# Two-layer conditioned transformer: gated linear attention, forgetting attention, convolutional feed-forward

A Trainium2 kernel in Tile, and a series of changes to it. Each change is traced through the code, then its result is given.

The kernel runs 256 tokens of width 2048 through a gated linear attention mixer, a forgetting attention mixer and two feed-forward blocks with a short convolution, each modulated by columns computed from `c`. The large matrix products run in `stream_a` and `stream_b`, which take weights from the eight "w" slots of `ring`, split them into high and low parts, and accumulate in four PSUM banks of `psA`. Activations and operands share twelve 8 KiB slots of tag "s8" in the pool `big`, and small work is placed in the queue `side`, to be emitted between matmuls. `last_product` forms the final down projection in token layout as two column halves, adds the residual, and normalizes with sums of squares kept in `ssq`. Waits between engines come from the recorded tile accesses, while `tc.issue_after` adds only an order of issue.

## The inputs

The reference program's inputs, by name, type and shape:

~~~text
x: float32 [1, 256, 2048]
c: float32 [1, 2048]
w_mod: float32 [2, 2048, 12288]
b_mod: float32 [2, 12288]
norm_mix: float32 [2, 2048]
norm_ffn: float32 [2, 2048]
gla_w_in: float32 [1, 2048, 6160]
gla_w_gate: float32 [1, 16, 1024]
gla_b_gate: float32 [1, 1024]
gla_norm: float32 [1, 2048]
gla_w_out: float32 [1, 2048, 2048]
fox_w_in: float32 [1, 2048, 8208]
fox_b_f: float32 [1, 16]
fox_q_norm: float32 [1, 128]
fox_k_norm: float32 [1, 128]
fox_w_out: float32 [1, 2048, 2048]
ffn_w_up: float32 [2, 2048, 11264]
ffn_conv_w: float32 [2, 3, 11264]
ffn_conv_b: float32 [2, 11264]
ffn_w_down: float32 [2, 5632, 2048]
norm_final: float32 [2048]
~~~

## The kernel

This version passes the check below. Parts that the changes do not touch are left out, as marked.

~~~python
from collections import deque
from contextlib import ExitStack
import concourse.bass as bass
import concourse.tile as tile
from concourse import mybir
from concourse.masks import make_identity
from concourse._compat import with_exitstack
F32 = mybir.dt.float32
F32R = mybir.dt.float32r
BF16 = mybir.dt.bfloat16
I32 = mybir.dt.int32
AF = mybir.ActivationFunctionType
ALU = mybir.AluOpType
AX = mybir.AxisListType
PSUM = bass.MemoryType.PSUM
P = 128
D = 2048
T = 256
TT = T // P
KT = D // P
DFF = 5632
FT = DFF // P
EPS = 1e-6
RANK = 16
CH = 64
GH = 4
FH = 16
SECT = {"sh_m": 0, "sc_m": 1, "g_m": 2, "sh_f": 3, "sc_f": 4, "g_f": 5}
RING = 8
LOOK = 6
AHEAD = 3
WIDE = 4
SLOAD = 100
STAGE = 3
NEAR = 25
FREE = 0
PEND = 3
BLOCKS = (4, 5, 7)
HEAD = 4
STARTS = (0, 4, 9, 16)
ORDERS = (("q", "k", "v0", "v1", "r0", "r1", "a"),) * 2 + (("q", "a", "k", "v0", "v1", "r0", "r1"),)
KEEP = (3, 11, 6, 4)
FIRST = (6, 0)
SLOW = 0.0
TAIL = 3
SB = 4
LAG = 3
REST = 2
T2 = 5
T1 = 4
PS = (6, 2)
GP0 = 1.3
GP1 = 1.2
NTS = 4
DEFER = True
N5 = 8
MARKS = (4, 9, 16)
BUMP = 1.5
EASE = (4, 5)
EARLY = 3
BG0, BG1 = 1.1, 1.1
N1, N2, N3, N4 = 22, 151, 150, 154
LATE = -3.0
WAIT = 6
FP = (1.0, 1.2)
CONV_PACE = 0.7
ORDERED = ("v",)
NBIG = 12
FILL = (0, 7)
FIRST_ORDER = (0, 2, 1)
GATE_AT = 7
TURNS = (0, 2, 1, 3, 4, 6, 5, 7)
HELD = (16, 48)
WCOLS = 1024 + 64
# ... lines 75 to 83 left out
):
    nc = tc.nc
    const = ctx.enter_context(tc.tile_pool(name="const", bufs=1))
    ring = ctx.enter_context(tc.tile_pool(name="ring", bufs=RING))
    big = ctx.enter_context(tc.tile_pool(name="big", bufs=NBIG))
    accp = ctx.enter_context(tc.tile_pool(name="accp", bufs=2))
    split = ctx.enter_context(tc.tile_pool(name="split", bufs=AHEAD + 1))
    tmp = ctx.enter_context(tc.tile_pool(name="tmp", bufs=2))
    dram = ctx.enter_context(tc.tile_pool(name="dram", bufs=1, space=bass.MemoryType.DRAM))
    psA = ctx.enter_context(tc.tile_pool(name="psA", bufs=PS[0], space=PSUM))
    psM = ctx.enter_context(tc.tile_pool(name="psM", bufs=PS[1], space=PSUM)) if PS[1] else psA
# ... lines 95 to 99 left out
    def bigt(shape, s="big"):
        return big.tile(shape, F32, tag="s8", name=nm(s))
    def ringt(shape, s="w"):
        return ring.tile(shape, F32, tag="w", name=nm(s))
    def t2(s="t2"):
        return tmp.tile([P, 512], F32, tag="t2", bufs=T2, name=nm(s))
    def t23(s="t2"):
        return t2(s).rearrange("p (j t) -> p j t", j=2)
    def t1(s="t1"):
        return tmp.tile([P, T], F32, tag="t1", bufs=T1, name=nm(s))
    def split_pair(n_, moving):
        o1, o2 = (0, 0) if moving else HELD
        hi = split.tile([P, WCOLS], F32R, tag="wh", name=nm("wh"))[:, o1:o1 + n_]
        lo = split.tile([P, WCOLS], F32R, tag="wl", name=nm("wl"))[:, o2:o2 + n_]
        return hi, lo
    def split_w(src, moving, after=None):
        n_ = src.shape[-1]
        hi, lo = split_pair(n_, moving)
# ... lines 118 to 127 left out
    def misc():
        return psM.tile([P, 512], F32, tag="m" if PS[1] else "a", name=nm("pm"))
    ident = const.tile([P, P], F32, name="ident")
    make_identity(nc, ident)
    spare = const.tile([48, FH], F32, name="spare")
    nc.vector.memset(spare, 0.0)
    ones = const.tile([P, P], F32, name="ones")
    nc.vector.memset(ones, 1.0)
    one = ones[:, 0:1]
    onesD = const.tile([P, P], F32, name="onesD")
    nc.vector.memset(onesD, 1.0 / D)
    fill = const.tile([P, 512], BF16, name="fill")
    nc.vector.memset(fill, 1.0)
    epsc = const.tile([P, 1], F32, name="epsc")
    nc.vector.memset(epsc, EPS)
    quad = const.tile([P, P], F32, name="quad")
# ... lines 144 to 146 left out
    tri = const.tile([P, P], F32, name="tri")
    nc.gpsimd.affine_select(out=tri, in_=ones, pattern=[[1, P]], compare_op=ALU.is_ge,
                            fill=0.0, base=0, channel_multiplier=-1)
    mgla = const.tile([P, P], F32, name="mgla")
    nc.vector.tensor_scalar_mul(mgla, tri, 1.0 / 16.0)
    nc.vector.memset(mgla[0:CH, CH:P], 0.0)
    crow = ringt([P, P], "crow")
    nc.sync.dma_start(out=crow[:KT, :], in_=c.rearrange("b (r p) -> (b r) p", p=P))
    rows = ringt([P, P], "rows")
    r0 = {}
    n = 0
    for key, src, cnt_r in (
        ("nmix", norm_mix.rearrange("l (r p) -> (l r) p", p=P), 2 * KT),
        ("nffn", norm_ffn.rearrange("l (r p) -> (l r) p", p=P), 2 * KT),
        ("nfin", norm_final.rearrange("(r p) -> r p", p=P), KT),
        ("gnorm", gla_norm.rearrange("l (r p) -> (l r) p", p=P), KT),
        ("qn", fox_q_norm, 1),
# ... lines 164 to 171 left out
    craw = const.tile([P, KT], F32, name="craw")
    nc.vector.tensor_copy(out=craw, in_=pcv[:, :KT])
    vec = const.tile([P, P], F32, name="vec")
    cT = const.tile([P, KT], F32, name="cT")
    cth = const.tile([P, KT], F32, name="cth")
    cz = bigt([P, KT, 32], "cz")
    nc.vector.memset(cz, 0.0)
    nc.scalar.activation(cth, craw, AF.Tanh, scale=0.5)
    nc.vector.scalar_tensor_tensor(out=cth, in0=cth, scalar=1.0, in1=craw, op0=ALU.add, op1=ALU.mult)
    nc.vector.tensor_scalar_mul(cT, cth, 0.5)
    nc.vector.tensor_copy(out=cz[:, :, 0:1], in_=cT.rearrange("p (k o) -> p k o", o=1))
    gnm = vec[:, r0["gnorm"]:r0["gnorm"] + KT]
    qgain = vec[:, r0["qn"]:r0["qn"] + 1]
    kgain = vec[:, r0["kn"]:r0["kn"] + 1]
    nfin = vec[:, r0["nfin"]:r0["nfin"] + KT]
    bm = const.tile([P, 192], F32, name="bm")
    brows = []
# ... lines 189 to 191 left out
    def turn_rows():
        pv = misc()
        nc.tensor.transpose(pv[:, :nrows], rows[:nrows, :], ident[:nrows, :nrows])
        nc.vector.tensor_copy(out=vec[:, :nrows], in_=pv[:, :nrows])
        nc.vector.tensor_scalar_mul(vec[:, r0["qn"]:r0["qn"] + 1], vec[:, r0["qn"]:r0["qn"] + 1], float(P) ** -0.5)
        pb = misc()
        for hh in range(2):
# ... lines 199 to 201 left out
    cw = const.tile([P, 8, R88], F32, name="cw")
    def load_conv():
        cr = ringt([P, 8, P], "crow")
        nc.sync.dma_start(out=cr[:R88, 0:6, :], in_=ffn_conv_w.rearrange("l t (r p) -> r (l t) p", p=P))
        nc.sync.dma_start(out=cr[:R88, 6:8, :], in_=ffn_conv_b.rearrange("l (r p) -> r l p", p=P))
        def turn(j0):
            def f():
                pc = misc()
                with tc.issue_after(order["mm"]):
                    for j in range(4):
                        nc.tensor.transpose(pc[:, j * R88:(j + 1) * R88], cr[:R88, j0 + j, :], ident[:R88, :R88])
                nc.vector.tensor_copy(out=cw[:, j0:j0 + 4, :], in_=pc[:, :4 * R88].rearrange("p (j r) -> p j r", j=4))
            return f
        side.extend([lambda: None] * 9 + [turn(0), lambda: None, turn(4)])
    bfc = const.tile([FH, 1], F32, name="bfc")
    mod = const.tile([P, 12, KT], F32, name="mod")
    bg = deque()
    deferred = []
    resting = deque()
    startup = {"last": None, "left": SLOAD}
    def sync_load(out, in_):
        with ExitStack() as es:
            if startup["left"] > 0 and startup["last"] is not None:
                startup["left"] -= 1
                es.enter_context(tc.issue_after(startup["last"]))
            startup["last"] = nc.sync.dma_start(out=out, in_=in_).ins
    def mod_tasks(l, key, f0=0, fn=D, wide=False, defer=False, turn=False):
        s = SECT[key]
        width = fn // -(-fn // 1024)
        per = 1
        while 2 * per * width <= (2048 if wide else 1024):
            per *= 2
        def chunk(c0, kt, st):
            def load():
                st[kt] = bigt([P, per, width], "wm") if wide else ringt([P, per, width], "wm")
                src = w_mod[l, kt * P:(kt + per) * P, s * D + c0:s * D + c0 + width]
                sync_load(st[kt], src.rearrange("(k p) m -> p k m", p=P))
            def f():
                wt = st.pop(kt)
                last = kt + per == KT
                for j in range(per):
                    k = kt + j
                    col = cT[:, k:k + 1]
                    if k == 0:
                        st["a"] = accp.tile([P, 1024], F32, tag="acc", name=nm("acc"))[:, :width]
                        nc.vector.tensor_scalar(out=st["a"], in0=wt[:, j, :], scalar1=col, scalar2=None, op0=ALU.mult)
                    else:
                        nc.vector.scalar_tensor_tensor(out=st["a"], in0=wt[:, j, :], scalar=col, in1=st["a"],
                                                       op0=ALU.mult, op1=ALU.add)
                if last and defer:
                    deferred.append(finish)
                elif last:
                    if not turn:
                        st["r"] = tmp.tile([P, 32], F32, tag="red32", name=nm("red"))
                        for q0 in range(0, width, 512):
                            qn = min(512, width - q0)
                            tq = t2("mt")[:, :qn]
                            nc.vector.transpose(out=tq, in_=st["a"][:, q0:q0 + qn])
                            nc.vector.tensor_reduce(out=st["r"][:, q0 // 32:(q0 + qn) // 32], in_=tq
                                                    .rearrange("p (j k) -> p j k", k=32), axis=AX.X, op=ALU.add)
                    resting.append([1 if turn and wide else REST, finish])
            def finish():
                m0, mn = c0 // P, width // P
                if defer:
                    pt = psA.tile([P, 512], F32, tag="a", name=nm("pt"))
# ... lines 267 to 270 left out
                elif turn:
                    red = tmp.tile([P, 8], F32, tag="red", name=nm("red"))
# ... lines 273 to 275 left out
                for q0 in range(0, mn if turn else 0, 4):
# ... lines 277 to 282 left out
                    for m in range(min(4, mn - q0)):
                        blk = pt[:, m * P:(m + 1) * P]
                        nc.scalar.activation(blk, blk, AF.Copy, accum_out=red[:, q0 + m:q0 + m + 1])
                dst = mod[:, l * 6 + s, m0:m0 + mn]
                b0 = l * 96 + s * KT + m0
                if defer:
                    return lambda: into(dst, red, m0, mn, b0)
                into(dst, red if turn else pt, m0, mn, b0)
            def into(dst, red, m0, mn, b0):
                if defer or turn:
                    nc.vector.tensor_tensor(out=dst, in0=red[:, :mn], in1=bm[:, b0:b0 + mn], op=ALU.add)
                else:
                    pt = red
# ... lines 296 to 359 left out
    def drain_side():
        while side:
            side.popleft()()
    def set_pace(n_halves):
        pace["bg"] = (len(bg) + len(pending)) / float(n_halves)
        pace["acc"] = 0.0
    def rsqrt(dst, src, scale, nn):
        v = tmp.tile([P, 16], F32, tag="rs_v", name=nm("rv"))
        t = tmp.tile([P, 16], F32, tag="rs_t", name=nm("rt"))
        v, t = v[:, :nn], t[:, :nn]
        nc.vector.tensor_scalar(out=v, in0=src, scalar1=0.5 * scale, scalar2=0.5 * EPS, op0=ALU.mult, op1=ALU.add)
        q = dst
        nc.vector.tensor_scalar(out=q.bitcast(I32), in0=v.bitcast(I32), scalar1=1, scalar2=None,
                                op0=ALU.logical_shift_right)
        nc.vector.tensor_scalar(out=q.bitcast(I32), in0=q.bitcast(I32), scalar1=-1.0,
                                scalar2=float(0x5F3759DF - 0x00400000), op0=ALU.mult, op1=ALU.add)
        for i in range(3):
            nc.gpsimd.tensor_tensor(out=t, in0=v, in1=q, op=ALU.mult)
            nc.gpsimd.tensor_tensor(out=t, in0=t, in1=q, op=ALU.mult)
            nc.gpsimd.tensor_scalar(out=t, in0=t, scalar1=-1.0, scalar2=1.5, op0=ALU.mult, op1=ALU.add)
            nc.gpsimd.tensor_tensor(out=q, in0=t, in1=q, op=ALU.mult)
    def bcast_cols(cols, sign=1.0):
        pb = misc()
        for i, col in enumerate(cols):
            dg = tmp.tile([P, P], F32, tag="dg", name=nm("dg"))
# ... lines 385 to 388 left out
    xT = const.tile([P, KT, T], F32, name="xT")
    def fetch_x():
        xs = [bigt([P, D], "xtok") for _ in range(TT)]
        for tt in range(TT):
            nc.sync.dma_start(out=xs[tt], in_=x[0, tt * P:(tt + 1) * P, :])
        return xs
    def load_x(xs, between):
        for m in range(0, KT, 2):
            px = misc()
            for j in range(2):
                for tt in range(TT):
                    order["x"] = nc.tensor.transpose(px[:, j * T + tt * P:j * T + (tt + 1) * P],
                                                     xs[tt][:, (m + j) * P:(m + j + 1) * P], ident).ins
            nc.scalar.copy(out=xT[:, m:m + 2, :], in_=px.rearrange("p (j t) -> p j t", j=2))
            stat(m)
        half_sum()
        with tc.issue_after(between()):
            token_sum(ss["t"][:, 0, :], True, True)
    ss = {}
    def stat(m, end=False):
        if m == 0:
            ss["t"] = tmp.tile([P, 2, T], F32, tag="ss", bufs=1, name=nm("ss"))
            nc.scalar.activation(ss["t"], xT[:, 0:2, :], AF.Square)
            return
        sq = t23("sq")
        order["a"] = nc.scalar.activation(sq, xT[:, m:m + 2, :], AF.Square).ins
        if end and m == KT // 2:
            warm = tmp.tile([P, 1], F32, tag="warm", bufs=1, name=nm("warm"))
            nc.scalar.activation(warm, sq[:, 0, 0:1], AF.Abs_reciprocal_sqrt, bias=epsc)
        nc.vector.tensor_tensor(out=ss["t"], in0=ss["t"], in1=sq, op=ALU.add)
    def last_stat(m):
        sq = t2("sq")[:, :T]
        order["a"] = nc.scalar.activation(sq, xT[:, m, :], AF.Square).ins
        if m in (KT - 6, KT - 3):
            ss["q"] = sq
        elif m == KT - 1:
            with tc.issue_after(order["m"]):
                token_sum(ss["t"][:, 0, :], True, False)
                token_sum(ss["q"], False, False)
                token_sum(sq, False, True)
        else:
            more(sq)
    def more(sq):
        order["g"] = nc.vector.tensor_tensor(out=ss["t"][:, 0, :], in0=ss["t"][:, 0, :], in1=sq, op=ALU.add).ins
    def half_sum():
        nc.vector.tensor_tensor(out=ss["t"][:, 0, :], in0=ss["t"][:, 0, :], in1=ss["t"][:, 1, :], op=ALU.add)
    def token_sum(sq, first, last):
        if first:
            ss["p"] = misc()
        order["s"] = nc.tensor.matmul(ss["p"][:, :T], onesD, sq, start=first, stop=last, skip_group_check=True).ins
    def table_root(q, src, scale):
        v = tmp.tile([P, 16], F32, tag="rs_v", name=nm("rv"))[:, :4]
        t = tmp.tile([P, 16], F32, tag="rs_t", name=nm("rt"))[:, :4]
        nc.gpsimd.tensor_scalar(out=v, in0=src, scalar1=scale, scalar2=EPS, op0=ALU.mult, op1=ALU.add)
        def rest():
            with tc.issue_after(order["c"]):
                nc.scalar.activation(q, v, AF.Abs_reciprocal_sqrt)
            nc.gpsimd.tensor_tensor(out=t, in0=v, in1=q, op=ALU.mult)
            nc.gpsimd.tensor_tensor(out=t, in0=t, in1=q, op=ALU.mult)
            nc.gpsimd.tensor_scalar(out=t, in0=t, scalar1=-0.5, scalar2=1.5, op0=ALU.mult, op1=ALU.add)
            nc.gpsimd.tensor_tensor(out=q, in0=t, in1=q, op=ALU.mult)
        return rest
    def token_rstd(q, n_):
        root_step(q, ss["p"][:, :n_], t1("ra")[:, :n_])
    def root_step(q, src, t):
        order["r"] = nc.scalar.activation(q, src, AF.Abs_reciprocal_sqrt, bias=epsc).ins
        refine(q, src, t)
    def refine(q, src, t):
        nc.vector.scalar_tensor_tensor(out=t, in0=src, scalar=EPS, in1=q, op0=ALU.add, op1=ALU.mult)
        nc.vector.scalar_tensor_tensor(out=t, in0=t, scalar=-0.5, in1=q, op0=ALU.mult, op1=ALU.mult)
        return nc.vector.scalar_tensor_tensor(out=q, in0=t, scalar=1.5, in1=q, op0=ALU.add, op1=ALU.mult).ins
    def lazy(make, nk, ahead, block=None):
        made = []
        def get(k, ahead=ahead):
            top = nk - 1 if block is None else min(b for b in (*block, nk) if b > k) - 1
            while len(made) <= min(k + ahead, top):
                made.append(make(len(made)))
            return made[k]
        return get
    def make_h(l, kind):
        rb = tmp.tile([P, T + 48], F32, tag="rb", bufs=1, name=nm("rb"))[:, :T]
# ... lines 470 to 474 left out
        def first_part(m, on_act):
# ... lines 476 to 479 left out
            if on_act:
                return nc.scalar.activation(hi, t, AF.Identity, scale=sc, bias=sh).ins, ins
            with tc.issue_after(ins):
                return nc.vector.tensor_scalar(out=hi, in0=t, scalar1=sc, scalar2=sh, op0=ALU.mult, op1=ALU.add).ins
        def begin():
            st["t"] = big.tile([P, 2, 4, T], F32R, tag="s8", name=nm("h"))
# ... lines 486 to 488 left out
            order["u"] = order["v"]
            src_p = ss["p"][:, :T]
            with tc.issue_after(cast):
                root = nc.scalar.activation(rb, src_p, AF.Abs_reciprocal_sqrt, bias=epsc).ins
            with tc.issue_after(order["u"]):
                edge = first_part(0, False)
            with tc.issue_after(root):
                cast = nc.scalar.copy(out=hi[:, 512:], in_=src[:, 512:]).ins
            with tc.issue_after(edge):
                with tc.issue_after(cast):
# ... lines 499 to 514 left out
        def make(m):
            if m % 4 == 0 and (m or not lead):
                st["t"] = big.tile([P, 2, 4, T], F32R, tag="s8", name=nm("h"))
# ... lines 518 to 574 left out
    def raw_operand(tiles, nk):
        st = {}
        def make(k):
            if k % 4 == 0:
                st["t"] = big.tile([P, 2, 4, T], F32R, tag="s8", name=nm("op"))
# ... lines 580 to 645 left out
    def banks():
        return [psA.tile([P, 2, T], F32, tag="a", name=nm("pa")) for _ in range(4)]
    def preload(ps, base):
        if base is not None:
            for b in range(4):
                nc.scalar.copy(out=ps[b], in_=base[:, b, :])
    def stream_a(kts, cols, rhs, done=None, base=None):
        ps = banks()
        held = []
# ... lines 655 to 727 left out
    def lead_parts(a, b):
        return (a, 0), (a, 2), (b, 0), (a, 1), (b, 2), (b, 1)
    def stream_b(kts, c0, lhs, base=None, extra=None, done=None):
        ps = [b.rearrange("p j t -> p (j t)") for b in banks()]
        preload(ps, base)
# ... lines 733 to 789 left out
    def narrow(kts, c0, nn, lhs):
# ... lines 791 to 800 left out
        return pa
    def residual(l, key, m0):
        def done(i, ps):
            pair, j, m = i // 2, i % 2, m0 + i
            nc.vector.scalar_tensor_tensor(out=xT[:, m, :], in0=ps[pair][:, j, :], scalar=modcol(l, key, m),
                                           in1=xT[:, m, :], op0=ALU.mult, op1=ALU.add)
            if m >= KT - 6:
                last_stat(m)
            elif j == 1:
                stat(m0 + 2 * pair, m0 > 0)
                if m == KT - 7:
                    half_sum()
                    more(ss["q"])
# ... lines 814 to 819 left out
    ALL = list(range(KT))
    def log_sigmoid(dst, z, e, bias=None):
        nc.scalar.activation(e, z, AF.Abs)
        nc.scalar.activation(e, e, AF.Exp, scale=-1.0)
        nc.scalar.activation(e, e, AF.Ln, bias=1.0)
        nc.vector.scalar_tensor_tensor(out=dst, in0=z, scalar=0.0, in1=e, op0=ALU.min, op1=ALU.subtract)
    def gla(l, h):
# ... lines 827 to 835 left out
        def fold(key, ps):
            if key == "a":
                if key not in parts:
                    parts[key] = tmp.tile([RANK + 1, 3 * P], F32, tag="k1", bufs=1, name="aT")
# ... lines 840 to 860 left out
    def gla_rest(l, kts, pieces, piece, fold, parts):
# ... lines 862 to 869 left out
        le = bigt([P, TT, 1024], "le")
        def gate_z(tt, hf):
            def f():
                pz = misc()
                nc.tensor.matmul(pz, aT[:, tt * P:(tt + 1) * P], wg[:, hf * 512:(hf + 1) * 512],
                                 start=True, stop=True)
                nc.scalar.copy(out=la[:, tt, hf * 512:(hf + 1) * 512], in_=pz)
# ... lines 877 to 893 left out
            def f():
                pb = misc()
                pb3 = pb.rearrange("p (j t) -> p j t", j=2)
                for j in range(2):
                    for tt in range(TT):
                        nc.tensor.matmul(pb3[:, j, tt * P:(tt + 1) * P], la[:, tt, (f0 + j) * P:(f0 + j + 1) * P],
                                         mgla, start=True, stop=True)
                nc.scalar.activation(eb[:, f0:f0 + 2, :], pb3, AF.Exp)
                nc.scalar.activation(enb[:, f0:f0 + 2, :], pb3, AF.Exp, scale=-1.0)
                bs = t23("bs")
                nc.scalar.copy(out=bs, in_=pb3)
                for j in range(2):
                    b3 = bs[:, j, :192].rearrange("p (n c) -> p n c", c=CH)
                    e3 = ee[:, f0 + j, :].rearrange("p (n c) -> p n c", c=CH)
                    nc.vector.tensor_tensor(out=e3, in0=b3[:, :, CH - 1:CH].to_broadcast([P, 3, CH]), in1=b3,
                                            op=ALU.subtract)
                nc.scalar.activation(ee[:, f0:f0 + 2, :], ee[:, f0:f0 + 2, :], AF.Exp)
# ... lines 911 to 926 left out
            def f():
                fs = slice(f0, f0 + 4)
                nc.vector.scalar_tensor_tensor(out=qd[:, fs, :], in0=qd[:, fs, :], scalar=1.0 / 16.0,
                                               in1=eb[:, fs, :], op0=ALU.mult, op1=ALU.mult)
                dec1 = eb[:, fs, 127:128].to_broadcast([P, 4, CH])
                dec2 = eb[:, fs, 191:192].to_broadcast([P, 4, CH])
                nc.vector.tensor_tensor(out=q23[:, fs, 0:64], in0=qd[:, fs, 128:192], in1=dec1, op=ALU.mult)
                nc.vector.tensor_tensor(out=q23[:, fs, 64:128], in0=qd[:, fs, 192:256], in1=dec2, op=ALU.mult)
                nc.vector.tensor_tensor(out=q23[:, fs, 128:192], in0=q23[:, fs, 64:128], in1=dec1, op=ALU.mult)
# ... lines 936 to 941 left out
            def f():
                fs = slice(f0, f0 + 4)
                nc.vector.tensor_tensor(out=kend[:, fs, :], in0=kinv[:, fs, :192], in1=ee[:, fs, :], op=ALU.mult)
                nc.vector.tensor_tensor(out=kinv[:, fs, :], in0=kinv[:, fs, :], in1=enb[:, fs, :], op=ALU.mult)
# ... lines 946 to 948 left out
        pvar = tmp.tile([P, 8], F32, tag="pvar", bufs=1, name="pvar")
        grs = tmp.tile([P, 8], F32, tag="grs", bufs=1, name="grs")
# ... lines 951 to 958 left out
            def f():
                pace["acc"] += 0.4
                pa_ = misc()
                for m_ in range(4):
                    for n_ in range(m_, 4):
                        col = n_ * CH if m_ < 2 else 256 + (n_ - 2) * CH
                        row = (m_ % 2) * CH
                        src = kinv if n_ == m_ else kend
                        qs = qside(n_, m_)
                        for j in range(2):
                            fi = 2 * hd + j
                            nc.tensor.matmul(pa_[row:row + CH, col:col + CH], src[:, fi, m_ * CH:(m_ + 1) * CH],
                                             qs(fi), start=(j == 0), stop=(j == 1))
                at = t2("at")
                nc.gpsimd.memset(at[CH:P, 0:CH], 0.0)
                nc.gpsimd.memset(at[CH:P, 256:256 + CH], 0.0)
                nc.scalar.copy(out=at[0:CH, 0:384], in_=pa_[0:CH, 0:384])
                nc.vector.tensor_copy(out=at[CH:P, CH:256], in_=pa_[CH:P, CH:256])
                nc.vector.tensor_copy(out=at[CH:P, 320:384], in_=pa_[CH:P, 320:384])
                dv = at.rearrange("p (j t) -> p j t", j=2)[:, :, 0:P]
                nc.gpsimd.affine_select(out=dv, in_=dv, pattern=[[0, 2], [1, P]], compare_op=ALU.is_ge,
                                        fill=0.0, base=0, channel_multiplier=-1)
                ats[hd] = at
            return f
        def apply(hd):
            def f():
                pace["acc"] += 0.9
                at = ats[hd]
                sqs = []
                for b in range(2):
                    po = misc().rearrange("p (j t) -> p j t", j=2)
                    for j in range(2):
                        fi = hd * 4 + b * 2 + j
                        nc.tensor.matmul(po[:, j, :], vtile(0, fi), at[:, 0:256],
                                         start=True, stop=False)
                        nc.tensor.matmul(po[:, j, P:T], vtile(1, fi), at[:, 256:384],
                                         start=False, stop=True)
                    sq = t23("gsq")
                    sqs.append(sq)
                    nc.scalar.activation(sq, po, AF.Square)
                    m0 = hd * 4 + b * 2
                    for m in (m0, m0 + 1):
                        nc.scalar.activation(oT[m // 8][:, m % 8, :], po[:, m - m0, :], AF.Identity,
                                             scale=gnm[:, m:m + 1])
                sq = sqs[0]
                nc.vector.tensor_tensor(out=sq, in0=sq, in1=sqs[1], op=ALU.add)
                nc.vector.tensor_tensor(out=sq[:, 0, :], in0=sq[:, 0, :], in1=sq[:, 1, :], op=ALU.add)
                ats[hd] = sq
            return f
        def var(hd):
            def f():
                sq = ats.pop(hd)
                pq = misc()
                with tc.issue_after(order["mm"]):
                    for tt in range(TT):
                        nc.tensor.matmul(pq[:, tt:tt + 1], sq[:, 0, tt * P:(tt + 1) * P], one, start=True, stop=True)
                nc.vector.tensor_copy(out=pvar[:, 2 * hd:2 * hd + 2], in_=pq[:, 0:2])
# ... lines 1016 to 1018 left out
            def f():
                roots[hd] = table_root(grs[:, 2 * hd:2 * hd + 4], pvar[:, 2 * hd:2 * hd + 4], 1.0 / 512.0)
# ... lines 1021 to 1024 left out
            def f():
                pb = bcast_cols([grs[:, 2 * hd:2 * hd + 1], grs[:, 2 * hd + 1:2 * hd + 2]])
                m = hd * 4
                o = oT[m // 8][:, m % 8:m % 8 + 4, :]
                nc.vector.tensor_tensor(out=o, in0=o, in1=pb[:, :T].rearrange("p (o t) -> p o t", o=1)
                                        .to_broadcast([P, 4, T]), op=ALU.mult)
# ... lines 1031 to 1040 left out
            def f():
                r_ = parts["r%d" % g][:, b, :]
                th = t2("th")
                nc.scalar.activation(th, r_, AF.Silu)
                o = oT[g][:, 2 * b:2 * b + 2, :].rearrange("p j t -> p (j t)")
                nc.vector.tensor_tensor(out=o, in0=o, in1=th, op=ALU.mult)
# ... lines 1047 to 1061 left out
    GW = KT * FH + P - FH
    raw_gate = {}
    def load_gate():
        raw_gate["w"] = w_ = tmp.tile([P, GW], F32, tag="k1", bufs=1, name="rg")
# ... lines 1066 to 1068 left out
    def fox(l, h):
        lf = t1("lf")[:FH, :]
        lfe = t1("lfe")[:FH, :]
        cumt = tmp.tile([P, 2, FH], F32, tag="cumt", bufs=1, name="cumt")
        ltok = tmp.tile([P, 2, 48], F32, tag="ltok", bufs=1, name="ltok")[:, :, :FH]
        crows = dram.tile([FH, T], F32, name="crows")
# ... lines 1075 to 1094 left out
        def gate_part(k):
            if k == GATE_AT - 2:
                with ExitStack() as es:
                    es.enter_context(tc.issue_after(order["c"]))
                    es.enter_context(tc.issue_after(order["v"]))
                    st = big.tile([P, 2, 512], F32R, tag="s8", name=nm("nw"))
# ... lines 1101 to 1127 left out
        def qk_group(c0, gain, dst):
            ps = stream_b(ALL, c0, h)
            tok = bigt([P, 4, 512], "tok")
            var = tmp.tile([P, 16], F32, tag="qvar", name=nm("qvar"))
            rs = tmp.tile([P, 16], F32, tag="qrs", name=nm("qrs"))
# ... lines 1133 to 1143 left out
            tok4 = tok.rearrange("p b (h d) -> p (b h) d", h=4)
            def fin(hp):
                def f():
                    pt = misc().rearrange("p (j t) -> p j t", j=2)
                    for j in range(2):
                        hh = hp * 2 + j
                        for tt in range(TT):
                            blk = (tt * 2 + hh // 4) * 4 + hh % 4
                            nc.vector.tensor_scalar(out=tok4[:, blk, :], in0=tok4[:, blk, :],
                                                    scalar1=rs[:, blk:blk + 1], scalar2=None, op0=ALU.mult)
                            nc.tensor.transpose(pt[:, j, tt * P:(tt + 1) * P], tok4[:, blk, :], ident)
                    nc.scalar.activation(dst[:, hp * 2:hp * 2 + 2, :], pt, AF.Identity, scale=gain)
# ... lines 1156 to 1162 left out
        def key_row(hd):
            s = rows_of[hd] = tmp.tile([P, 3 * P], F32, tag="s", bufs=SB, name=nm("s"))
            nc.sync.dma_start(out=s[:, P:3 * P], in_=crows[hd:hd + 1, :].to_broadcast([P, T]))
        def soft(hd):
            def f():
# ... lines 1168 to 1182 left out
                mx = tmp.tile([P, 8], F32, tag="mx", name=nm("mx"))
# ... lines 1184 to 1195 left out
            def f():
                s = pts.pop(hd)
                p_ = misc()
                for b in range(3):
                    nc.tensor.transpose(p_[:, b * P:(b + 1) * P], s[:, b * P:(b + 1) * P], ident)
                pts[hd] = t2("pt")[:, :3 * P]
                nc.scalar.copy(out=pts[hd], in_=p_[:, :3 * P])
            return f
        def apply(hd):
            def f():
                pt = pts.pop(hd)
                po = misc()
                nc.tensor.matmul(po[:, 0:T], vt[0][:, hd * P:(hd + 1) * P], pt[:, 0:T], start=True, stop=False)
                nc.tensor.matmul(po[:, P:T], vt[1][:, hd * P:(hd + 1) * P], pt[:, T:3 * P], start=False, stop=True)
                nc.scalar.activation(oT[hd // 8][:, hd % 8, :], po[:, :T], AF.Copy, scale=0.5)
# ... lines 1211 to 1228 left out
            def f():
                o = oT[g][:, 2 * b:2 * b + 2, :]
                nc.vector.scalar_tensor_tensor(out=o, in0=th, scalar=1.0, in1=o, op0=ALU.add, op1=ALU.mult)
            return f
        rhs = raw_operand(oT, KT)
        for g in range(2):
# ... lines 1235 to 1238 left out
            for b in range(4):
                th = t23("thf")
                nc.scalar.activation(th, ps[b], AF.Tanh, scale=0.5)
                opened.append(open_gate(th, g, b))
            if g == 0:
                side.extendleft(reversed(opened))
                side.append(lambda: rhs(0))
            else:
                side.extend(opened)
        pace["side"], pace["sacc"] = 1.0, 0.0
        add_residual(l, "g_m", ALL, rhs)
    def ffn(l, h, first_blocks):
        act = [bigt([P, 8, T], "act") for _ in range((FT + 7) // 8)]
        def conv(u, r):
            y = t1("y")
            nc.scalar.activation(y, u, AF.Identity, scale=cw[:, l * 3 + 2, r:r + 1], bias=cw[:, 6 + l, r:r + 1])
            nc.vector.scalar_tensor_tensor(out=y[:, 1:], in0=u[:, :T - 1], scalar=cw[:, l * 3 + 1, r:r + 1],
                                           in1=y[:, 1:], op0=ALU.mult, op1=ALU.add)
# ... lines 1257 to 1260 left out
            def f():
                y = conv(u, m)
                nc.scalar.activation(u, y, AF.Silu)
            return f
        def val(u, m, sg):
            def f():
                y = conv(u, FT + m)
                nc.vector.tensor_tensor(out=act[m // 8][:, m % 8, :], in0=sg, in1=y, op=ALU.mult)
            return f
        def drain_psum(ps, u=None):
            u = bigt([P, 8, T], "u") if u is None else u
            for b in range(4):
                nc.scalar.copy(out=u[:, 2 * b:2 * b + 2, :], in_=ps[b])
            return u
        pace["side"], pace["sacc"] = CONV_PACE, 0.0
# ... lines 1276 to 1280 left out
        if n_first:
            kts, between, after = first_blocks
            end = fetched["use"] + n_first * len(kts)
            hooks[end - 2] = between
            hooks[end - 1] = lambda: h(len(ALL) - len(kts), 0)
            for c0 in groups[:n_first]:
                us[c0] = drain_psum(stream_a(kts, [(c0, 1024)], h))
            rest = ALL[len(kts):]
        for gi, c0 in enumerate(groups):
# ... lines 1290 to 1292 left out
            else:
                if n_first and gi == n_first:
                    after()
                us[c0] = drain_psum(stream_a(ALL, [(c0, 1024)], h))
            g = gi // 2
            if gi % 2 == 0:
                side.extend(gate(us[c0][:, m, :], g * 8 + m) for m in range(8))
            else:
                side.extend(val(us[c0][:, m, :], g * 8 + m, us[groups[gi - 1]][:, m, :]) for m in range(8))
        rhs = raw_operand(act, FT)
        side.appendleft(lambda: rhs(0))
        u = drain_psum(stream_a(ALL, [(5 * 1024, 512), (DFF + 5 * 1024, 512)], h))
        side.extend(gate(u[:, m, :], 40 + m) for m in range(4))
        side.extend(val(u[:, 4 + m, :], 40 + m, u[:, m, :]) for m in range(4))
        if l == 1:
            last_product(l, list(range(FT)), rhs)
        else:
            add_residual(l, "g_f", list(range(FT)), rhs)
    def last_product(l, kts, rhs):
        scr = dram.tile([KT, P], F32, name="scr")
        gain_row = norm_final.rearrange("(o d) -> o d", o=1)
        o, rows_ = [], []
        ssq = tmp.tile([P, 2, 8], F32, tag="ssq", bufs=1, name="ssq")
        def gate_row():
            rows_.extend((bigt([P, D], "grow"), bigt([P, D], "nfb")))
            pt = misc()
            nc.tensor.transpose(pt[:KT, :P], mod[:, l * 6 + SECT["g_f"], :], ident)
            row = t1("gr")[:KT, :P]
            nc.vector.tensor_copy(out=row, in_=pt[:KT, :P])
            nc.sync.dma_start(out=scr, in_=row)
            nc.sync.dma_start(out=rows_[0], in_=scr.rearrange("(o m) p -> o (m p)", o=1).to_broadcast([P, D]))
            nc.sync.dma_start(out=rows_[1], in_=gain_row.to_broadcast([P, D]))
        def by_tokens(tt, m0):
            def f():
                if m0 == 0:
                    o.append(bigt([P, D], "ot"))
                pt = misc()
                for j in range(4):
                    nc.tensor.transpose(pt[:, j * P:(j + 1) * P], xT[:, m0 + j, tt * P:(tt + 1) * P], ident)
                nc.scalar.copy(out=o[tt][:, m0 * P:(m0 + 4) * P], in_=pt)
            return f
        def add(tt, q, src):
            cs = slice(q * 512, (q + 1) * 512)
            dst = o[tt][:, cs]
            y = t2("yg")
            with ExitStack() as es:
                if tt * q > 1:
                    es.enter_context(tc.issue_after(order["k" if q == 2 else "add"]))
                nc.vector.tensor_tensor(out=y, in0=src, in1=rows_[0][:, cs], op=ALU.mult)
            order["add"] = nc.vector.tensor_tensor(out=dst, in0=dst, in1=y, op=ALU.add).ins
            order["sq"] = nc.scalar.activation(y, dst, AF.Square, scale=float(D) ** -0.5, accum_out=ssq[:, tt, q:q + 1]).ins
            if q < 2:
                nc.vector.tensor_tensor(out=dst, in0=dst, in1=rows_[1][:, cs], op=ALU.mult)
        ps = stream_b(kts, 0, rhs)
        drain_side()
        first = bigt([P, 4, 512], "fh")
        for b in range(4):
            nc.scalar.copy(out=first[:, b, :], in_=ps[b])
        side.extend([lambda: None] * 4)
        side.extend(by_tokens(tt, m0) for tt in range(TT) for m0 in range(0, KT, 4))
        side.append(gate_row)
        side.extend([lambda: None] * 4)
        side.extend(lambda tt=tt, hf=hf: add(tt, hf, first[:, tt * 2 + hf, :]) for tt in range(TT) for hf in range(2))
        side.append(lambda: nc.scalar.activation(ssq[:, 1, 7:8], ssq[:, 1, 1:2], AF.Abs_reciprocal_sqrt,
                                                 bias=epsc))
        def part(tt, q):
            return o[tt][:, q * 512:(q + 1) * 512]
        def scaled(tt, q, eng, after=None):
            dst, r = part(tt, q), ssq[:, tt, 5:6]
            with ExitStack() as es:
                if after is not None:
                    es.enter_context(tc.issue_after(after))
                if eng == "act":
                    nc.scalar.activation(dst, dst, AF.Identity, scale=r)
                elif eng == "vec":
                    nc.vector.tensor_scalar(out=dst, in0=dst, scalar1=r, scalar2=None, op0=ALU.mult)
                else:
                    nc.vector.scalar_tensor_tensor(out=dst, in0=dst, scalar=r, in1=rows_[1][:, q * 512:(q + 1) * 512],
                                                   op0=ALU.mult, op1=ALU.mult)
            nc.sync.dma_start(out=out[0, tt * P:(tt + 1) * P, q * 512:(q + 1) * 512], in_=dst)
        def root(tt):
            v, q, t = (ssq[:, tt, j:j + 1] for j in (4, 5, 6))
            nc.vector.tensor_reduce(out=v, in_=ssq[:, tt, 0:4], axis=AX.X, op=ALU.add)
            nc.scalar.activation(q, v, AF.Abs_reciprocal_sqrt, bias=epsc)
            order["k"] = refine(q, v, t)
        def done(tt, hf, ps):
            q = 2 + hf
            add(tt, q, ps[tt * 2 + hf])
            if (tt, q) != (1, 3):
                nc.gpsimd.tensor_tensor(out=part(tt, q), in0=part(tt, q), in1=rows_[1][:, q * 512:(q + 1) * 512],
                                        op=ALU.mult)
            if (tt, q) == (0, 3):
                root(0)
                scaled(0, 0, "act")
                scaled(0, 2, "act")
            elif (tt, q) == (1, 2):
                scaled(0, 1, "act", order["sq"])
            elif (tt, q) == (1, 3):
                scaled(0, 3, "vec", order["add"])
                root(1)
                scaled(1, 2, "vec")
                scaled(1, 0, "act")
                scaled(1, 3, "both")
                scaled(1, 1, "act")
        stream_b(kts, 1024, rhs, done=done)
    def plan_ffn(l):
        w = ffn_w_up[l]
        groups = []
        for g in range(5):
            groups += [g * 1024, DFF + g * 1024]
        n_first = FIRST[l]
        for c0 in groups[:n_first]:
            plan_stream(w, ALL[:8], [(c0, 1024)])
        for gi, c0 in enumerate(groups):
            plan_stream(w, ALL[8:] if gi < n_first else ALL, [(c0, 1024)])
        plan_stream(w, ALL, [(5 * 1024, 512), (DFF + 5 * 1024, 512)])
# ... lines 1409 to 1432 left out
    def early_load(key, f0, j):
        early[key, f0, j] = wt = bigt([P, 4, HEAD * P], "wm")
        c0 = SECT[key] * D + f0 * P
        src = w_mod[0, 4 * j * P:(4 * j + 4) * P, c0:c0 + HEAD * P]
        sync_load(wt, src.rearrange("(k p) m -> p k m", p=P))
    def early_sum(key, f0, j):
        wt = early.pop((key, f0, j))
        if j == 0:
            early[key, f0] = psA.tile([P, 512], F32, tag="a", name=nm("pe"))
# ... lines 1442 to 1445 left out
    def early_finish(key, f0):
        rows_ = t2("er")
        order["f"] = nc.scalar.copy(out=rows_, in_=early.pop((key, f0))).ins
        pt = misc()
        for m in range(HEAD):
            order["o"] = nc.tensor.matmul(pt[:, m:m + 1], rows_[:, m * P:(m + 1) * P], one, start=(m == 0),
                                          stop=(m == HEAD - 1), skip_group_check=True).ins
        dst = mod[:, SECT[key], f0:f0 + HEAD]
        b0 = SECT[key] * KT + f0
        nc.vector.tensor_tensor(out=dst, in0=pt[:, :HEAD], in1=bm[:, b0:b0 + HEAD], op=ALU.add)
        if key == "sc_m":
            n0 = r0["nmix"] + f0
            nc.vector.scalar_tensor_tensor(out=dst, in0=dst, scalar=1.0, in1=vec[:, n0:n0 + HEAD], op0=ALU.add,
                                           op1=ALU.mult)
    todo = [(key, 0, j) for key in ("sc_m", "sh_m") for j in range(4)]
# ... lines 1461 to 1472 left out
    for i, args in enumerate(todo):
# ... lines 1474 to 1481 left out
        if args[0] == "sh_m":
            if i < len(todo) - 1:
                pw = psA.tile([P, 512], F32, tag="a", name=nm("pw"))
# ... lines 1485 to 1527 left out
    def settle():
        set_pace(N2)
        load_gate()
# ... lines 1531 to 1543 left out
_INS = ["x", "c", "w_mod", "b_mod", "norm_mix", "norm_ffn", "gla_w_in", "gla_w_gate", "gla_b_gate", "gla_norm",
        "gla_w_out", "fox_w_in", "fox_b_f", "fox_q_norm", "fox_k_norm", "fox_w_out", "ffn_w_up", "ffn_conv_w",
        "ffn_conv_b", "ffn_w_down", "norm_final"]
_OUTS = [((1, T, D), "float32")]
def kernel(**inputs):
# ... lines 1549 to 1555 left out
    for name in _INS:
        a = _np.ascontiguousarray(inputs[name])
        arrays[f"in_{name}_dram"] = a
        args.append(nc.dram_tensor(f"in_{name}_dram", a.shape, _mybir.dt.from_np(a.dtype), kind="ExternalInput").ap())
    for i, (shape, dtype) in enumerate(_OUTS):
        dt = _mybir.dt.from_np(_np.dtype(dtype))
        args.append(nc.dram_tensor(f"out_{i}_dram", shape, dt, kind="ExternalOutput").ap())
# ... lines 1563 to 1567 left out
~~~

## The check

Each version is built for the chip and then run in the instruction-level simulator with its race detector on. The run must end, and the outputs must be finite and agree with the reference within bounds. A version can fail by a data race (a PSUM bank conflict among them), a semaphore race, a deadlock, NaN or inf, wrong values, a read of memory that it has not written, or a refusal by the build. The simulator fills memory that was never written with NaN and refuses most reads of bytes that still belong to an earlier tile. Tile gives a tile its slot at its first write; tiles of one tag take their slots in the order in which the code first writes them, while other ready work may be reordered; a deadlock over slots is found when the kernel is built.

## Change 1, to the kernel above

This one passes the check and is taken as given; a later change starts from it.

~~~diff
--- before.py
+++ after.py
@@ -218,6 +218,7 @@
     bg = deque()
     deferred = []
     resting = deque()
+    fin = {}
     startup = {"last": None, "left": SLOAD}
     def sync_load(out, in_):
         with ExitStack() as es:
~~~

## Change 2, on top of change 1

~~~diff
--- before.py
+++ after.py
@@ -423,6 +423,9 @@
         if m in (KT - 6, KT - 3):
             ss["q"] = sq
         elif m == KT - 1:
+            if fin:
+                ss["last"] = sq
+                return
             with tc.issue_after(order["m"]):
                 token_sum(ss["t"][:, 0, :], True, False)
                 token_sum(ss["q"], False, False)
@@ -1336,12 +1339,9 @@
             cs = slice(q * 512, (q + 1) * 512)
             dst = o[tt][:, cs]
             y = t2("yg")
-            with ExitStack() as es:
-                if tt * q > 1:
-                    es.enter_context(tc.issue_after(order["k" if q == 2 else "add"]))
-                nc.vector.tensor_tensor(out=y, in0=src, in1=rows_[0][:, cs], op=ALU.mult)
-            order["add"] = nc.vector.tensor_tensor(out=dst, in0=dst, in1=y, op=ALU.add).ins
-            order["sq"] = nc.scalar.activation(y, dst, AF.Square, scale=float(D) ** -0.5, accum_out=ssq[:, tt, q:q + 1]).ins
+            nc.vector.tensor_tensor(out=y, in0=src, in1=rows_[0][:, cs], op=ALU.mult)
+            nc.vector.tensor_tensor(out=dst, in0=dst, in1=y, op=ALU.add)
+            nc.scalar.activation(y, dst, AF.Square, scale=float(D) ** -0.5, accum_out=ssq[:, tt, q:q + 1])
             if q < 2:
                 nc.vector.tensor_tensor(out=dst, in0=dst, in1=rows_[1][:, cs], op=ALU.mult)
         ps = stream_b(kts, 0, rhs)
@@ -1354,47 +1354,24 @@
         side.append(gate_row)
         side.extend([lambda: None] * 4)
         side.extend(lambda tt=tt, hf=hf: add(tt, hf, first[:, tt * 2 + hf, :]) for tt in range(TT) for hf in range(2))
-        side.append(lambda: nc.scalar.activation(ssq[:, 1, 7:8], ssq[:, 1, 1:2], AF.Abs_reciprocal_sqrt,
-                                                 bias=epsc))
-        def part(tt, q):
-            return o[tt][:, q * 512:(q + 1) * 512]
-        def scaled(tt, q, eng, after=None):
-            dst, r = part(tt, q), ssq[:, tt, 5:6]
-            with ExitStack() as es:
-                if after is not None:
-                    es.enter_context(tc.issue_after(after))
-                if eng == "act":
-                    nc.scalar.activation(dst, dst, AF.Identity, scale=r)
-                elif eng == "vec":
-                    nc.vector.tensor_scalar(out=dst, in0=dst, scalar1=r, scalar2=None, op0=ALU.mult)
-                else:
-                    nc.vector.scalar_tensor_tensor(out=dst, in0=dst, scalar=r, in1=rows_[1][:, q * 512:(q + 1) * 512],
-                                                   op0=ALU.mult, op1=ALU.mult)
-            nc.sync.dma_start(out=out[0, tt * P:(tt + 1) * P, q * 512:(q + 1) * 512], in_=dst)
-        def root(tt):
+        side.append(lambda: nc.scalar.activation(ssq[:, 0, 7:8], epsc, AF.Abs_reciprocal_sqrt))
+        def done(tt, hf, ps):
+            add(tt, 2 + hf, ps[tt * 2 + hf])
+            if hf == 0:
+                return
             v, q, t = (ssq[:, tt, j:j + 1] for j in (4, 5, 6))
             nc.vector.tensor_reduce(out=v, in_=ssq[:, tt, 0:4], axis=AX.X, op=ALU.add)
             nc.scalar.activation(q, v, AF.Abs_reciprocal_sqrt, bias=epsc)
-            order["k"] = refine(q, v, t)
-        def done(tt, hf, ps):
-            q = 2 + hf
-            add(tt, q, ps[tt * 2 + hf])
-            if (tt, q) != (1, 3):
-                nc.gpsimd.tensor_tensor(out=part(tt, q), in0=part(tt, q), in1=rows_[1][:, q * 512:(q + 1) * 512],
-                                        op=ALU.mult)
-            if (tt, q) == (0, 3):
-                root(0)
-                scaled(0, 0, "act")
-                scaled(0, 2, "act")
-            elif (tt, q) == (1, 2):
-                scaled(0, 1, "act", order["sq"])
-            elif (tt, q) == (1, 3):
-                scaled(0, 3, "vec", order["add"])
-                root(1)
-                scaled(1, 2, "vec")
-                scaled(1, 0, "act")
-                scaled(1, 3, "both")
-                scaled(1, 1, "act")
+            refine(q, v, t)
+            for i in (0, 2, 1, 3):
+                cs = slice(i * 512, (i + 1) * 512)
+                dst = o[tt][:, cs]
+                if i < 2:
+                    nc.scalar.activation(dst, dst, AF.Identity, scale=q)
+                else:
+                    nc.vector.scalar_tensor_tensor(out=dst, in0=dst, scalar=q, in1=rows_[1][:, cs], op0=ALU.mult,
+                                                   op1=ALU.mult)
+                nc.sync.dma_start(out=out[0, tt * P:(tt + 1) * P, cs], in_=dst)
         stream_b(kts, 1024, rhs, done=done)
     def plan_ffn(l):
         w = ffn_w_up[l]
~~~

The change adds an early return on `fin` to `last_stat` and rewrites the end of `last_product` without its `issue_after` edges, GpSimd products and `scaled`/`root` helpers. Two things are to be checked: whether `fin` is empty whenever `last_stat` reaches `KT - 1`, so that the `token_sum` calls are issued, and whether each quarter of `o[tt]` is squared into `ssq` before its single multiplication by `rows_[1]`.

The test in `last_stat` reads the outer dictionary made by `fin = {}`; `def fin(hp):` is bound inside `qk_group` and is local to it. The kernel at the top is complete without that dictionary, so its other lines cannot store into it, and no added line stores into it. At `m == KT - 1` the test is false, and the three `token_sum` calls run, the first with start set and the third with stop set.

`add` writes `y`, adds it to `dst`, squares `dst` with `accum_out=ssq[:, tt, q:q + 1]`, and then multiplies by `rows_[1]` only under `if q < 2`. That product overwrites what the square reads, so the tracked accesses place a wait between ScalarE and VectorE. Quarters 2 and 3 meet `rows_[1]` in the `scalar_tensor_tensor` of `done`, whose scalar comes from the reduction over all four columns of `ssq`, hence after their squares. Quarters 0 and 1 receive only `scale=q` there. Each quarter meets `rows_[1]` once. The removed `issue_after` edges carried issue order only, so no data wait goes with them.

Verdict: it passes the check.

Result: the version passed the check.

## Change 3, on top of change 2

~~~diff
--- before.py
+++ after.py
@@ -218,7 +218,6 @@
     bg = deque()
     deferred = []
     resting = deque()
-    fin = {}
     startup = {"last": None, "left": SLOAD}
     def sync_load(out, in_):
         with ExitStack() as es:
@@ -423,9 +422,6 @@
         if m in (KT - 6, KT - 3):
             ss["q"] = sq
         elif m == KT - 1:
-            if fin:
-                ss["last"] = sq
-                return
             with tc.issue_after(order["m"]):
                 token_sum(ss["t"][:, 0, :], True, False)
                 token_sum(ss["q"], False, False)
@@ -1314,18 +1310,17 @@
             add_residual(l, "g_f", list(range(FT)), rhs)
     def last_product(l, kts, rhs):
         scr = dram.tile([KT, P], F32, name="scr")
-        gain_row = norm_final.rearrange("(o d) -> o d", o=1)
         o, rows_ = [], []
         ssq = tmp.tile([P, 2, 8], F32, tag="ssq", bufs=1, name="ssq")
         def gate_row():
             rows_.extend((bigt([P, D], "grow"), bigt([P, D], "nfb")))
+            nc.sync.dma_start(out=rows_[1], in_=norm_final.rearrange("(o d) -> o d", o=1).to_broadcast([P, D]))
             pt = misc()
             nc.tensor.transpose(pt[:KT, :P], mod[:, l * 6 + SECT["g_f"], :], ident)
             row = t1("gr")[:KT, :P]
             nc.vector.tensor_copy(out=row, in_=pt[:KT, :P])
             nc.sync.dma_start(out=scr, in_=row)
             nc.sync.dma_start(out=rows_[0], in_=scr.rearrange("(o m) p -> o (m p)", o=1).to_broadcast([P, D]))
-            nc.sync.dma_start(out=rows_[1], in_=gain_row.to_broadcast([P, D]))
         def by_tokens(tt, m0):
             def f():
                 if m0 == 0:
@@ -1335,28 +1330,27 @@
                     nc.tensor.transpose(pt[:, j * P:(j + 1) * P], xT[:, m0 + j, tt * P:(tt + 1) * P], ident)
                 nc.scalar.copy(out=o[tt][:, m0 * P:(m0 + 4) * P], in_=pt)
             return f
+        side.extend(by_tokens(tt, m0) for m0 in range(0, KT, 4) for tt in range(TT))
+        side.append(gate_row)
         def add(tt, q, src):
             cs = slice(q * 512, (q + 1) * 512)
-            dst = o[tt][:, cs]
             y = t2("yg")
             nc.vector.tensor_tensor(out=y, in0=src, in1=rows_[0][:, cs], op=ALU.mult)
-            nc.vector.tensor_tensor(out=dst, in0=dst, in1=y, op=ALU.add)
-            nc.scalar.activation(y, dst, AF.Square, scale=float(D) ** -0.5, accum_out=ssq[:, tt, q:q + 1])
-            if q < 2:
-                nc.vector.tensor_tensor(out=dst, in0=dst, in1=rows_[1][:, cs], op=ALU.mult)
+            def f():
+                dst = o[tt][:, cs]
+                nc.vector.tensor_tensor(out=dst, in0=dst, in1=y, op=ALU.add)
+                nc.scalar.activation(y, dst, AF.Square, scale=float(D) ** -0.5, accum_out=ssq[:, tt, q:q + 1])
+                if q < 2:
+                    nc.vector.tensor_tensor(out=dst, in0=dst, in1=rows_[1][:, cs], op=ALU.mult)
+            return f
         ps = stream_b(kts, 0, rhs)
         drain_side()
-        first = bigt([P, 4, 512], "fh")
-        for b in range(4):
-            nc.scalar.copy(out=first[:, b, :], in_=ps[b])
-        side.extend([lambda: None] * 4)
-        side.extend(by_tokens(tt, m0) for tt in range(TT) for m0 in range(0, KT, 4))
-        side.append(gate_row)
-        side.extend([lambda: None] * 4)
-        side.extend(lambda tt=tt, hf=hf: add(tt, hf, first[:, tt * 2 + hf, :]) for tt in range(TT) for hf in range(2))
+        for tt in range(TT):
+            for hf in range(2):
+                side.append(add(tt, hf, ps[tt * 2 + hf]))
         side.append(lambda: nc.scalar.activation(ssq[:, 0, 7:8], epsc, AF.Abs_reciprocal_sqrt))
         def done(tt, hf, ps):
-            add(tt, 2 + hf, ps[tt * 2 + hf])
+            add(tt, 2 + hf, ps[tt * 2 + hf])()
             if hf == 0:
                 return
             v, q, t = (ssq[:, tt, j:j + 1] for j in (4, 5, 6))
~~~

The change removes `fin`, queues `by_tokens` and `gate_row` before the first `stream_b`, and splits `add` into an immediate product from PSUM and a deferred sum, without `first`. Two things are to be checked: whether the "s8" slots suffice when `o` and `rows_` are first written during that stream, and whether the four held `y` tiles leave the "t2" slots every later writer needs.

The pool `big` has `NBIG = 12` slots of tag "s8". Six `act` tiles feed the first `stream_b`; `raw_operand` takes one "op" tile per four blocks, 11 for `FT = 44`, two from each `act` but the last, which gives one. Both streams take the same `rhs`, so an "op" tile lives into the second. The first two queued `by_tokens` entries write both "ot" tiles, live until the output.

With seven "op" tiles made, three `act` tiles are used up: 3 `act` + 7 "op" + 2 "ot" = 12. The thirteenth is "nfb", which `gate_row` now writes first, or the eighth "op" tile if `gate_row` comes later. The three `act` tiles need the next "op" tile, which stands behind "nfb" in the tag's order or has no slot itself. The seven "op" tiles need the second stream; `psA` has six banks, so that stream needs two of the first stream's four, which wait for the later "op" tiles and for products reading `rows_[0]`, first written after "nfb". Nothing can release a slot; weight splits and ring loads for later blocks then fill their own four and eight slots.

In "t2", four held `y` tiles leave one of `T2 = 5`, but these products are never reached. Without "nfb", 11 "op" and 2 "ot" would already make 13.

Verdict: it deadlocks.

Result: the version deadlocked.

~~~text
DeadlockException: Deadlock detected!
Tile nfb_3668_26109 (needed by I-26110, InstDMACopy from kernel.py::1317) is waiting for a slot of tag 's8' of pool 'big' (bufs=12); all of that tag's slots are held by act_2833_19514, act_2834_19515, act_2835_19516, op_3508_25041, op_3575_25579, op_3591_25671, op_3606_25758, op_3623_25852, op_3640_25948, op_3656_26043, ot_3618_25827, ot_3627_25873.
Tile wh_3685_26196 (needed by I-26198, InstTensorCopy from kernel.py::122) is waiting for a slot of tag 'wh' of pool 'split' (bufs=4); all of that tag's slots are held by wh_3672_26119, wh_3676_26140, wh_3679_26158, wh_3682_26178.
[cut]
~~~

## Change 4, on top of change 2

~~~diff
--- before.py
+++ after.py
@@ -218,7 +218,6 @@
     bg = deque()
     deferred = []
     resting = deque()
-    fin = {}
     startup = {"last": None, "left": SLOAD}
     def sync_load(out, in_):
         with ExitStack() as es:
@@ -423,9 +422,6 @@
         if m in (KT - 6, KT - 3):
             ss["q"] = sq
         elif m == KT - 1:
-            if fin:
-                ss["last"] = sq
-                return
             with tc.issue_after(order["m"]):
                 token_sum(ss["t"][:, 0, :], True, False)
                 token_sum(ss["q"], False, False)
@@ -1314,18 +1310,17 @@
             add_residual(l, "g_f", list(range(FT)), rhs)
     def last_product(l, kts, rhs):
         scr = dram.tile([KT, P], F32, name="scr")
-        gain_row = norm_final.rearrange("(o d) -> o d", o=1)
         o, rows_ = [], []
         ssq = tmp.tile([P, 2, 8], F32, tag="ssq", bufs=1, name="ssq")
         def gate_row():
             rows_.extend((bigt([P, D], "grow"), bigt([P, D], "nfb")))
+            nc.sync.dma_start(out=rows_[1], in_=norm_final.rearrange("(o d) -> o d", o=1).to_broadcast([P, D]))
             pt = misc()
             nc.tensor.transpose(pt[:KT, :P], mod[:, l * 6 + SECT["g_f"], :], ident)
             row = t1("gr")[:KT, :P]
             nc.vector.tensor_copy(out=row, in_=pt[:KT, :P])
             nc.sync.dma_start(out=scr, in_=row)
             nc.sync.dma_start(out=rows_[0], in_=scr.rearrange("(o m) p -> o (m p)", o=1).to_broadcast([P, D]))
-            nc.sync.dma_start(out=rows_[1], in_=gain_row.to_broadcast([P, D]))
         def by_tokens(tt, m0):
             def f():
                 if m0 == 0:
~~~

The change removes `fin` and its branch, and moves the load of `norm_final` into `rows_[1]` to the front of `gate_row`, with `gain_row` written inline. Two things are to be checked: whether the "s8" tiles "nfb" and "grow" can obtain their slots with their first writes in the new order, and whether the load of `rows_[0]` still follows the completed write of `scr`.

Between the first write of "nfb" and that of "grow", `gate_row` takes `misc()`, a PSUM tile, a `t1` tile and `scr` in DRAM: none has tag "s8". The two tiles are equal in size and neighbours in the tag's order, so the move only swaps them. The load of "nfb" reads the input `norm_final` and needs nothing but a slot. The load of "grow" needs `scr`, `row`, `pt` and `mod`, none of which reads "nfb". The readers of `rows_` are the `add` entries queued behind `gate_row` and the later `done`. Slots come from the 11 "op" tiles as the second `stream_b` finishes with them, and its matmuls do not read `rows_`. No circle closes through the swap.

The store to `scr` is still written before the load of `rows_[0]` from it. The Trainium skill's page on DMA says that a shared queue does not order two such transfers; the completion semaphore does. `scr` is a pool tile, so its write and read are tracked and that wait is placed. The moved load touches neither `scr` nor `row`.

Verdict: it passes the check.

Result: the version passed the check.
